# A change to a kernel

A Trainium2 kernel in raw Bass. Each change is traced through the code before it is run; then its result is given, and at the end why.

## The inputs

From the reference program:

~~~python
D_MODEL = 1024
BATCH = 1
SEQ = 1024
DEPTH = 1
DEC_BATCH = 8
DEC_SEQ = 16
PAST_LEN = 1024
CHUNK = 64
A_PAST_CHUNKS = 8
A_BAND = A_PAST_CHUNKS + 1
A_REACH = A_PAST_CHUNKS * CHUNK
N_HEADS_A = 8
HEAD_DIM_A = 64
WIDTH_A = N_HEADS_A * HEAD_DIM_A
REL_CLIP = 128
N_HEADS_B = 4
HEAD_DIM_B = 128
WIDTH_B = N_HEADS_B * HEAD_DIM_B
CONV_W = 4
B_CONV_DIM = 3 * WIDTH_B
N_HEADS_X = 4
HEAD_DIM_X = D_MODEL // N_HEADS_X
N_MEM = 256
D_FF = 2816
EPS = 1e-6
OFF_A = 0
OFF_B = OFF_A + 3 * WIDTH_A
OFF_Z = OFF_B + B_CONV_DIM
OFF_BETA = OFF_Z + WIDTH_B
OFF_DECAY = OFF_BETA + N_HEADS_B
OFF_GATE = OFF_DECAY + N_HEADS_B
N_IN = OFF_GATE + 2 * D_MODEL
kernel_name = 'hybrid_stream_band_attn_gated_delta_step'
~~~

## The kernel

This version passes the check below. Parts that the changes do not touch are left out, as marked.

~~~python
from contextlib import ExitStack
import numpy as np
import concourse.bass as bass
from concourse import mybir
F32 = mybir.dt.float32
F32R = mybir.dt.float32r
ALU = mybir.AluOpType
ACT = mybir.ActivationFunctionType
AX_X = mybir.AxisListType.X
P = 128
D = 1024
KD = D // P
SEQ = 1024
DB, DS = 8, 16
T = SEQ + DB * DS
NT_TILES = T // P
THIRD = T // 3
FF = 2816
NFF = FF // P
HA, DHA, REACH, REL = 8, 64, 512, 128
HB, DHB, CW = 4, 128, 4
HX, DHX, NMEM = 4, 256, 256
WIN = REACH + P
# ... lines 24 to 29 left out
RING = 3
NPS = 4
class Counter:
    def __init__(self, nc, ctx, name):
        self.sem = ctx.enter_context(nc.semaphore(name))
        self.base = 0
        self.at_stage = []
    def at(self, k):
        return self.base + k
# ... lines 39 to 42 left out
def sharing(j, turn):
    return [u for u in range(turn) if slot(u, turn) == slot(j, turn)]
def last_use(j, turn):
    same = sharing(j, turn)
    at = same.index(j)
    return (0, same[at - 1]) if at else (1, same[-1])
def load_units(sp, k, first, turns, turn, at_turn=None, then=None, apart=0):
    def one(i, j):
# ... lines 51 to 53 left out
        sp.dma_start(k.w_raw[slot(j, turn)][:, :], k.units[k.host_unit(k.phase, i, first, j)])\
            .then_inc(k.raw_landed[slot(j, turn)].sem, 16)
# ... lines 56 to 73 left out
    k.ahead = units_ahead(k)
    for j in range(k.ahead):
        users = sharing(j, turn) or [turn - 1]
        sp.wait_ge(k.unit_split.sem, k.unit_split.at(turn * (turns - 1) + users[-1] + 1))
# ... lines 78 to 84 stand in the diff
        s, same = slot(j, turn), sharing(j, turn)
        back, last = last_use(j, turn)
        if not (isinstance(i, int) and i < back):
            used = first if isinstance(i, int) else jobs
            pool.wait_ge(k.dense_done.sem, k.dense_done.at(jobs[-1] * i + (used[last] - jobs[-1] * back)))
        elif left:
            pool.wait_ge(k.dense_done.sem, k.dense_done.at(left[s]))
        pool.wait_ge(k.raw_landed[s].sem, k.raw_landed[s].at(16 * len(same) * i + 16 * (same.index(j) + 1)))
        pool.tensor_tensor(k.w_hi[s][:, :], k.w_raw[s][:, :], k.zero[:, 0:1].to_broadcast([P, D]), ALU.add)\
            .then_inc(k.unit_hi.sem, 1)
        pool.wait_ge(k.unit_hi.sem, k.unit_hi.at(turn * i + (j + 1)))
        pool.tensor_tensor(k.w_lo[s][:, :], k.w_raw[s][:, :], k.w_hi[s][:, :].bitcast(F32),
                           ALU.subtract).then_inc(k.unit_split.sem, 1)
# ... lines 98 to 117 stand in the diff
        if part == 1 and between:
            between()
        for i, (wh, wl, xh, xl) in enumerate(tiles):
            mm = pe.matmul(out, wl if part == 2 else wh, (xl if part == 1 else xh)[:, n0:n1],
# ... lines 122 to 126 left out
    for sig in (k.unit_hi, k.unit_split):
# ... lines 128 to 130 left out
class Stage:
    def __init__(self, k, sync, gpsimd, tensor, scalar, vector):
        self.k, self.number, self.phase, self.first_unit = k, len(k.stages), k.phase, k.next_unit
        self.sync, self.gpsimd, self.tensor, self.scalar, self.vector = sync, gpsimd, tensor, scalar, vector
        for c in k.counters:
            c.at_stage.append(c.base)
        k.stages.append(self)
    def enter(self):
        k = self.k
        for c in k.counters:
# ... lines 141 to 147 stand in the diff
        @block.sync
        def _(sp):
            for s in stages:
                s.enter().sync(sp)
        @block.gpsimd
        def _(pool):
# ... lines 154 to 156 left out
        def _(pe):
# ... lines 158 to 160 left out
        def _(act):
# ... lines 162 to 164 left out
        def _(dve):
            for s in stages:
                s.enter().vector(dve)
class Filler:
    PIECES = 3 * KD
    def __init__(self, main, units, plan, ahead=0, period=None, shift=0, slots=None):
        self.main, self.units, self.plan, self.ahead = main, units, plan, ahead
        self.period, self.shift, self.slots = period or main + units, shift, slots
        self.count = 3 * units
        assert sum(plan) == self.count * self.PIECES, sum(plan)
    def jobs(self):
        return tuple(3 * (u + 1) for u in range(self.main + self.units))
    def products(self, k, pe, i, place, xh, xl):
        turn, per_turn = self.period, 3 * self.period
        slots = self.slots or [slot(u, turn) for u in range(turn)]
        first = sum(self.plan[:place])
        for m in range(first, first + self.plan[place]):
            g, r = 3 * self.main + m // self.PIECES, m % self.PIECES
            u, n, part, c = g // 3, g % 3, r // KD, r % KD
            if r == 0:
                if n == 0:
                    pe.wait_ge(k.unit_split.sem, k.unit_split.at(turn * i + (turn * self.ahead + self.shift + u + 1)))
                pe.wait_ge(k.evacuated.sem, k.evacuated.at(per_turn * i + (per_turn * self.ahead + 3 * self.shift + max(g + 1, 2))))
            w = (k.w_lo if part == 2 else k.w_hi)[slots[u]]
            mm = pe.matmul(k.ps[g % 2][:, 0:THIRD], w[:, c * P:(c + 1) * P],
                           (xl if part == 1 else xh)[:, c, n * THIRD:(n + 1) * THIRD], start=(r == 0),
                           stop=(r == self.PIECES - 1))
            if r == self.PIECES - 1:
                mm.then_inc(k.dense_done.sem, 1)
    def finished(self, place, places=1):
# ... lines 195 to 202 stand in the diff
    hid = nc.alloc_sbuf_tensor_at(name + "_hid", [P, 2, THIRD], F32, offset=work + 20 * T)
    JOBS = 36
# ... lines 205 to 218 stand in the diff
    def tensor(pe):
        def turn(i):
            order = order_of(i)
            for g, (u, n) in enumerate(order):
                if n == 0:
                    pe.wait_ge(k.unit_split.sem, k.unit_split.at(6 * i + (u + 1)))
# ... lines 225 to 228 left out
                if g < NPS:
                    pe.wait_ge(k.x_added.sem, k.x_added.at(24 * i + (g + 1)))
                else:
                    u0, n0 = order[g - NPS]
                    if u0 % 2 == 0:
                        pe.wait_ge(k.gate_ready.sem, k.gate_ready.at(6 * i + (gates_of(i).index((u0 // 2, n0)) + 1)))
                    else:
                        pe.wait_ge(k.gate_used.sem, k.gate_used.at(6 * i + (u0 // 2 * 3 + n0 + 1 + 3)))
# ... lines 237 to 246 stand in the diff
            pe.wait_ge(k.unit_split.sem, k.unit_split.at(6 * i + 6))
            for n in range(3):
                pe.wait_ge(k.h_ready.sem, k.h_ready.at(6 * i + (3 + n + 1)))
                for d in range(KD):
                    if g >= 12 + NPS:
                        pe.wait_ge(k.x_added.sem, k.x_added.at(24 * i + (g - 12 + 1)))
# ... lines 253 to 256 left out
                    tiles = [(k.w_hi[1 + c][:, d * P:(d + 1) * P], k.w_lo[1 + c][:, d * P:(d + 1) * P],
                              h_hi[:, c, :], h_lo[:, c, :]) for c in range(2)]
# ... lines 259 to 274 stand in the diff
            for c, n in gates or gates_of(i):
                g = at[2 * c, n]
                act.wait_ge(k.dense_done.sem, k.dense_done.at(JOBS * i + (g + 1)))
                act.wait_ge(k.gate_used.sem, k.gate_used.at(6 * i + (3 * c + n + 1)))
# ... lines 279 to 288 stand in the diff
            norm.gather(act, 2)
            norm.root(act, 2)
            turn(0, gates_of(0)[0:2])
            norm.upper(act, 2)
        if bias_rows:
            act.wait_ge(k.unit_split.sem, k.unit_split.at(3))
# ... lines 295 to 315 left out
    def vector(dve):
        def hidden(i, first, last):
            at = {un: g for g, un in enumerate(order_of(i))}
            for c in range(2):
                for n in range(3):
# ... lines 321 to 324 left out
                    cols = slice(n * THIRD, (n + 1) * THIRD)
                    dve.wait_ge(k.dense_done.sem, k.dense_done.at(JOBS * i + (g + 1)))
                    dve.wait_ge(k.gate_ready.sem, k.gate_ready.at(6 * i + (gates_of(i).index((c, n)) + 1)))
                    up = k.ps[g % NPS][:, 0:THIRD]
                    dve.tensor_tensor(hid[:, j % 2, :], up, gate[:, n, :], ALU.mult).then_inc(k.hid_made.sem, 1)
# ... lines 330 to 333 left out
                    dve.tensor_tensor(h_lo[:, c, cols], hid[:, j % 2, :], h_hi[:, c, cols].bitcast(F32),
                                      ALU.subtract).then_inc(k.h_ready.sem, 1)
        def turn(i, first=0):
            hidden(i, first, 6)
            g = 12
            for n in range(3):
                for d in range(KD):
                    dve.wait_ge(k.dense_done.sem, k.dense_done.at(JOBS * i + (g + 1)))
                    xs = x[:, d, n * THIRD:(n + 1) * THIRD]
# ... lines 343 to 366 stand in the diff
        sig.base += 6 * turns
    return stage
class NormSignals:
    def __init__(self, k, name):
        self.nsq, self.ntotal = k.counter(name + "_squared"), k.counter(name + "_total")
        self.nparts, self.ngathered = k.counter(name + "_parts"), k.counter(name + "_gathered")
        self.nln, self.nrinv = k.counter(name + "_ln"), k.counter(name + "_rinv")
        self.nscaled, self.nhi = k.counter(name + "_scaled"), k.counter(name + "_upper")
        self.nsplit = [k.counter(f"{name}_lower{h}") for h in range(2)]
        self.nout = [k.counter(f"{name}_stored{b}") for b in range(2)]
class Norm:
    def __init__(self, nc, k, signals, name, x, gains, hi, lo, work, width, cols, squares_at,
                 rinv_at=None, out=None, kept=None):
        self.k, self.s, self.x, self.gains, self.hi, self.lo, self.out = k, signals, x, gains, hi, lo, out
        self.nb, self.width = width // cols, cols
        self.tmp = nc.alloc_sbuf_tensor_at(name + "_tmp", [P, 2, KD, cols], F32, offset=work)
        self.rinv = nc.alloc_sbuf_tensor_at(name + "_rinv", [P, 2, cols], F32,
                                            offset=work + 8 * KD * cols if rinv_at is None else rinv_at)
        self.squares = nc.alloc_sbuf_tensor_at(name + "_squares", [P, KD, (kept or self.nb) * cols], F32, offset=squares_at)
        self.kept = kept or self.nb
    def cols(self, n):
        return slice(n * self.width, (n + 1) * self.width)
    def square_cols(self, n):
        return self.cols(n % self.kept)
    def square(self, act, n, halves=(0, 1)):
        s = self.s
        for h in halves:
# ... lines 394 to 403 stand in the diff
                           start=(c < 4), stop=(c >= 4), tile_position=(0, r))
        mm.then_inc(s.nparts.sem, 1)
    def total(self, pe, n):
        k, s = self.k, self.s
        pe.wait_ge(s.ngathered.sem, s.ngathered.at(n + 1))
        pe.matmul(k.ps[4 + n][:, 0:self.width], k.ones[:, :], self.rinv[:, n % 2, :], start=True, stop=True)\
            .then_inc(s.ntotal.sem, 1)
    def gather(self, act, n):
        k, s = self.k, self.s
        act.wait_ge(s.nparts.sem, s.nparts.at(n + 1))
        if n >= 2:
            act.wait_ge(s.nscaled.sem, s.nscaled.at(2 * (n - 1)))
        act.activation(self.rinv[:, n % 2, :], k.ps[4 + n][:, 0:self.width], ACT.Copy).then_inc(s.ngathered.sem, 1)
    def root(self, act, n):
        k, s = self.k, self.s
        act.wait_ge(s.ntotal.sem, s.ntotal.at(n + 1))
        r = self.rinv[:, n % 2, :]
        act.activation(r, k.ps[4 + n][:, 0:self.width], ACT.Ln, bias=k.eps[:, 0:1], scale=1.0 / (32 * D))\
            .then_inc(s.nln.sem, 1)
        act.wait_ge(s.nln.sem, s.nln.at(n + 1))
        act.activation(r, r, ACT.Exp, scale=-0.5).then_inc(s.nrinv.sem, 1)
    def scale(self, dve, n):
        s, b = self.s, n % 2
        if n >= 2 and self.out is None:
            dve.wait_ge(s.nsplit[0].sem, s.nsplit[0].at(n - 1))
            dve.wait_ge(s.nsplit[1].sem, s.nsplit[1].at(n - 1))
        elif n >= 2:
            dve.wait_ge(s.nout[b].sem, s.nout[b].at(32 * (n // 2)))
        for c in range(KD):
            self.scale_chunk(dve, n, c)
    def scale_chunk(self, dve, n, c):
        s, b = self.s, n % 2
        if c == 0:
            dve.wait_ge(s.nrinv.sem, s.nrinv.at(n + 1))
        mm = dve.scalar_tensor_tensor(out=self.tmp[:, b, c, :], in0=self.x[:, c, self.cols(n)],
                                      scalar=self.gains[:, c:c + 1], in1=self.rinv[:, b, :], op0=ALU.mult, op1=ALU.mult)
        if c % 4 == 3:
            mm.then_inc(s.nscaled.sem, 1)
    def upper(self, act, n, halves=(0, 1)):
        s = self.s
        for h in halves:
            c = slice(4 * h, 4 * h + 4)
            act.wait_ge(s.nscaled.sem, s.nscaled.at(2 * n + h + 1))
            act.activation(self.hi[:, c, self.cols(n)], self.tmp[:, n % 2, c, :], ACT.Copy).then_inc(s.nhi.sem, 1)
# ... lines 448 to 454 left out
    def tensor(self, pe):
        for n in range(self.nb):
            self.sums(pe, n)
            self.total(pe, n)
    def lower_both(self, dve, n):
        self.lower(dve, n, 0)
        self.lower(dve, n, 1)
# ... lines 462 to 473 left out
    def vector(self, dve, both=False):
        for n in range(self.nb):
            self.scale(dve, n)
            if self.out is None:
                self.lower(dve, n, 0)
                if both:
                    self.lower(dve, n, 1)
# ... lines 481 to 483 left out
    def done(self):
        s, nb = self.s, self.nb
        for sig, n in ((s.nsq, 2), (s.nparts, 1), (s.ngathered, 1), (s.ntotal, 1), (s.nln, 1), (s.nrinv, 1), (s.nscaled, 2)):
# ... lines 487 to 493 left out
def last_norm_phase(nc, k, norm):
    def sync(sp):
        for n in range(norm.nb):
            for h in range(2):
                c = slice(4 * h, 4 * h + 4)
                sp.wait_ge(norm.s.nscaled.sem, norm.s.nscaled.at(2 * n + h + 1))
                sp.dma_start(norm.out[:, c, norm.cols(n)], norm.tmp[:, n % 2, c]).then_inc(norm.s.nout[n % 2].sem, 16)
        for b in range(2):
            sp.wait_ge(norm.s.nout[b].sem, norm.s.nout[b].at(32 * len(range(b, norm.nb, 2))))
    def gpsimd(_):
        pass
    def tensor(pe):
        norm.sums(pe, 2)
        norm.total(pe, 2)
    def scalar(act):
        act.wait_ge(k.x_added.sem, k.x_added.at(NPS))
        norm.square(act, 2, (1,))
        norm.gather(act, 2)
        norm.root(act, 2)
    def vector(dve):
        norm.scale(dve, 1)
        norm.scale(dve, 2)
# ... lines 516 to 526 stand in the diff
        self.eps = nc.alloc_sbuf_tensor_at("eps", [P, 1], F32, offset=at + 1024)
        self.zero = nc.alloc_sbuf_tensor_at("zero", [P, 1], F32, offset=at + 1056)
        self.gains = nc.alloc_sbuf_tensor_at("gains", [P, 6 * KD], F32, offset=at + 1088)
        at += 1088 + 6 * KD * 4
        self.w_raw = [nc.alloc_sbuf_tensor_at(f"w_raw{s}", [P, D], F32, offset=at + 4096 * s) for s in range(RING)]
        self.w_hi = [nc.alloc_sbuf_tensor_at(f"w_hi{s}", [P, D], F32R, offset=at + 4096 * (RING + s))
                     for s in range(RING)]
        self.w_lo = [nc.alloc_sbuf_tensor_at(f"w_lo{s}", [P, D], F32R, offset=at + 4096 * (2 * RING + s))
                     for s in range(RING)]
# ... lines 536 to 538 left out
        self.raw_landed = [self.counter(f"raw_landed{s}") for s in range(RING)]
        self.unit_hi, self.unit_split = self.counter("unit_hi"), self.counter("unit_split")
        self.dense_done, self.evacuated = self.counter("dense_done"), self.counter("evacuated", 2)
        self.gate_ready, self.gate_used = self.counter("gate_ready"), self.counter("gate_used", 3)
        self.hid_made, self.h_ready = self.counter("hid_made"), self.counter("h_ready")
        self.x_added = self.counter("x_added", NPS)
        self.norm = [NormSignals(self, f"norm{b}") for b in range(2)]
        self.merged_hi, self.merged_split = self.counter("merged_hi"), self.counter("merged_split")
        self.x_loaded = self.counter("x_loaded")
        self.loaded = self.counter("loaded")
# ... lines 549 to 609 left out
        self.x_landed = [self.counter(f"x_landed{c}") for c in range(KD)]
# ... lines 611 to 626 left out
        self.b_loaded = self.counter("b_loaded")
        self.kv_done, self.s_out, self.yb_stored = (self.counter("kv_done", 1), self.counter("s_out", 48),
# ... lines 629 to 642 stand in the diff
        s = Counter(self.nc, self.ctx, name)
        self.counters.append(s)
# ... lines 645 to 647 left out
class BiasRows:
    def __init__(self, nc, k, work):
        self.k, self.far = k, NBIAS - (2 * REL + 1)
        self.rows = nc.alloc_sbuf_tensor_at("bias_rows", [P, HA, NBIAS], F32, offset=work)
# ... lines 652 to 654 left out
    def spread(self, dve):
        dve.wait_ge(self.k.table_loaded.sem, self.k.table_loaded.at(16))
        dve.tensor_copy(self.rows[:, :, 0:self.far], self.rows[:, :, self.far:self.far + 1]
                        .to_broadcast([P, HA, self.far])).then_inc(self.k.rows_made.sem, 1)
# ... lines 659 to 664 left out
class FirstHead:
    def __init__(self, nc, k, work):
        self.k, self.pad = k, nc.alloc_sbuf_tensor_at("b_pad", [P, 3, T], F32, offset=work)
# ... lines 668 to 679 left out
def attention_phase(nc, k, norm, decay, head, xh, xl, x, x_to, work):
    at = [work]
# ... lines 682 to 687 left out
    at[0] = work + 4 * KD * T
# ... lines 689 to 697 left out
    PAIRS, ND = HA // 2, 2
# ... lines 699 to 705 left out
    STEPS, SAMPLE, FULL = len(TILES), TILES.index(None), 4
# ... lines 707 to 731 left out
        load_units(sp, k, k.next_unit, 1, 7, then=store_x)
# ... lines 733 to 1172 left out
        at = [SBUF_END - 4 * (NM * P + DB) - 3 * 4 * KD * 8 - 32 * 3 - 736 - 3 * 160]
# ... lines 1174 to 1177 left out
        self.k, self.offset = k, at[0]
# ... lines 1179 to 1189 left out
        self.banks, self.raw, self.sums = (k.ps[7], k.ps[2], k.ps[3]), k.ps[7][:, 400:], k.ps[3]
    def load(self, sp):
        k = self.k
        for dst, src in ((self.consts[:], k.b_consts), (self.w8[:], k.w_beta_decay),
                         (self.rate[:], k.a_log.partition_broadcast(P)), (self.dtb[:], k.dt_bias.partition_broadcast(P)),
                         (self.gn[:], k.b_gain)):
# ... lines 1196 to 1212 left out
        for dst, m16, m in ((0, self.upto16, self.upto), (64, self.same16, k.ones[:, :])):
# ... lines 1214 to 1226 left out
    def scalar_behind(self, act):
        k, t2, t3 = self.k, self.t2, self.t3
        act.wait_ge(k.pre.sem, k.pre.at(10))
        act.activation(t2[:], t2[:], ACT.Exp).then_inc(k.pre_act.sem, 1)
        act.wait_ge(k.pre_act.sem, k.pre_act.at(5))
        act.wait_ge(k.pre.sem, k.pre.at(12))
        act.activation(self.per[:, :, 2, :], t3[:], ACT.Exp).then_inc(k.pre_act.sem, 1)
# ... lines 1234 to 1292 left out
    def __init__(self, nc, k, work):
        self.k = k
        def tile(name, t, c, n, dt):
            return nc.alloc_sbuf_tensor_at(name, [P, n, THIRD], dt, offset=work + 4 * (t * T + c * THIRD))
        self.hi = [tile(f"y_a_hi{n}", 0, 4 * n, 4, F32R) for n in range(2)]
        places = ([(5, 0, 3, 0), (7, 0, 1, 3)], [(7, 1, 2, 0), (9, 0, 2, 2)])
        self.raw, self.lo = ([[(c0, n, tile(f"y_a_{kind}{h}{c0}", t, c, n, dt)) for t, c, n, c0 in places[h]]
                              for h in range(2)] for kind, dt in (("raw", F32), ("lo", F32R)))
# ... lines 1301 to 1309 left out
    def upper(self, act, h):
        k = self.k
        act.wait_ge(k.ya_landed[h].sem, k.ya_landed[h].at(64))
        for c0, n, raw in self.raw[h]:
            a = act.activation(self.hi[h][:, c0:c0 + n, :], raw[:, :, :], ACT.Copy)
        a.then_inc(k.third_hi.sem, 1)
# ... lines 1316 to 1318 left out
        for (c0, n, raw), (_, _, lo) in zip(self.raw[h], self.lo[h]):
# ... lines 1320 to 1323 left out
def delta_phase(nc, k, decay, head, branch, xh, xl, work):
    at = [work]
# ... lines 1326 to 1330 left out
        return nc.alloc_sbuf_tensor_at(name, shape, F32, offset=offset)
# ... lines 1332 to 1357 left out
    ND = 2
    LV = 18
    KEYS = 6
    OUT_FROM = 6
    START, GROUP, BEFORE, AFTER, LEVEL = 0, 1, 4, 5, 6
    W = LEVEL + 2 * LV
    STEP, SAMPLE, END, LAST = W + 3, W + 19, W + 21, W + 22
    ZED = 2
    OWN = 1 + KEYS
# ... lines 1367 to 1585 left out
        def square(b, n, src):
            if not isinstance(n, int) or n >= 2:
                act.wait_ge(k.sq_summed.sem, k.sq_summed.at(n - 1))
            act.activation(sq[:, b, :], src, ACT.Square).then_inc(k.squared.sem, 1)
        def root(r, n, src, scale):
            act.wait_ge(k.sq_summed.sem, k.sq_summed.at(n + 1))
            act.activation(r, src[:, 0:THIRD], ACT.Ln, bias=k.eps[:, 0:1], scale=scale)\
                .then_inc(k.lned.sem, 1)
            act.wait_ge(k.lned.sem, k.lned.at(n + 1))
            act.activation(r, r, ACT.Exp, scale=-0.5).then_inc(k.rooted.sem, 1)
# ... lines 1596 to 1711 left out
    def vector(dve):
# ... lines 1713 to 1717 left out
        def finish_output(i, g, part, first=None):
# ... lines 1719 to 1727 left out
        def turn(i, final):
            rounds = 9 * i + KEYS
            first = rounds + (0 if final else KEYS)
# ... lines 1731 to 1849 left out
    for sig, n in ((k.squared, 9), (k.lned, 9), (k.sq_summed, 9), (k.rooted, 9),
# ... lines 1851 to 1856 left out
                   (k.s_final, 1), (k.s_out, 32), (k.o_scaled, 3), (k.o_normed, 3),
                   (k.nt_made, 3), (k.first_mask, 3), (k.s_decayed, 1)):
# ... lines 1859 to 1871 stand in the diff
            pe.wait_ge(k.evacuated.sem, k.evacuated.at(g + 1))
        elif g < 4:
            pe.wait_ge(k.pt_ready.sem, k.pt_ready.at(g - 3))
    def turn_last(self, pe):
        k = self.k
        pe.wait_ge(k.evacuated.sem, k.evacuated.at(2))
        for h in range(2):
            mm = pe.transpose(k.ps[3][:, h * P:(h + 1) * P], self.kv[:, 1, h * P:(h + 1) * P], k.ident[:, :])
        mm.then_inc(k.turned.sem, 1)
# ... lines 1881 to 1912 stand in the diff
            mm.then_inc(k.turned.sem, 1)
        for j in range(UNITS):
# ... lines 1915 to 1938 stand in the diff
            if j < UNITS:
                act.wait_ge(k.dense_done.sem, k.dense_done.at(j + 1))
                act.wait_ge(k.kv_slot[j % 2].sem, k.kv_slot[j % 2].at(32 * (j // 2) + 32))
                act.activation(kv[:, j % 2, :], k.ps[j % 2][:, 0:NMEM], ACT.Copy).then_inc(k.evacuated.sem, 1)
                act.wait_ge(k.evacuated.sem, k.evacuated.at(j + 1 + 2))
                act.dma_start(k.mem_out[j], kv[:, j % 2, :]).then_inc(k.kv_slot[j % 2].sem, 16)
            if j >= 1:
                act.wait_ge(k.turned.sem, k.turned.at(j))
                act.activation(nat[:, (j - 1) % 2, :], k.ps[2 + (j - 1) % 2][:, 0:NMEM], ACT.Copy)\
# ... lines 1948 to 1964 stand in the diff
    for b in range(2):
        k.kv_slot[b].base += 16 * n
# ... lines 1967 to 1971 left out
def merge_phase(nc, k, branch, yh, yl, y_raw, hi, lo, work):
    def pair(name, at):
        return nc.alloc_sbuf_tensor_at(name, [P, 2, THIRD], F32, offset=work + at)
# ... lines 1975 to 1977 left out
    order = job_order(KD)
# ... lines 1979 to 1989 left out
    def done(j):
        return HALVES.index((j, 1)) + 1 if j < FRONT else 2 * j + 2
# ... lines 1992 to 2140 left out
    for sig in (k.merged, k.gated, k.gate_sigmoid, k.merged_hi, k.merged_split):
# ... lines 2142 to 2147 left out
def residual_phase(nc, k, x, xh, xl, tail, o_raw=None, x_from=None, merged=False):
    front = RING if o_raw is not None else 0
    BACK = KD - RING
    order = [(u, n) for n in range(3) for u in range(front)] + [(u, n) for u in range(front, BACK) for n in range(3)] + \
        [(u, n) for n in range(3) for u in range(BACK, KD)]
    SUMMED = {3 * BACK + RING: 0, 3 * BACK + 2 * RING: 1}
# ... lines 2154 to 2156 left out
    left = (-6, 0, -12) if merged else (0, 0, -6 * HX)
# ... lines 2158 to 2231 left out
        for sig in (k.third_hi, k.third_split):
# ... lines 2233 to 2236 left out
    for sig in (k.dense_done, k.x_added):
        sig.base += len(order)
    return stage
def cross_phase(nc, k, norm, xh, xl, o_raw, room1, room2):
    at = {1: room1, 2: room2}
# ... lines 2242 to 2259 left out
    OWN = slice(2 * HX - 2, 2 * HX)
# ... lines 2261 to 2270 left out
        for dst, src in streams(HX - 1):
# ... lines 2272 to 2368 left out
    def scalar(act):
        def evacuate(i, g, ahead):
            u, n = (g // 3, g % 3) if ahead else (g % 2, g // 2)
            act.wait_ge(k.dense_done.sem, k.dense_done.at(6 * i + (6 * ahead + g + 1)))
            act.activation(qn[:, u, n * THIRD:(n + 1) * THIRD], k.ps[g % 2][:, 0:THIRD], ACT.Copy,
                           scale=DHX ** -0.5).then_inc(k.evacuated.sem, 1)
# ... lines 2375 to 2392 left out
        def turn(i, fill):
# ... lines 2394 to 2412 left out
            def copy_o(s):
# ... lines 2414 to 2418 left out
                if fill:
                    act.wait_ge(k.kv_slot[b].sem, k.kv_slot[b].at(16 * (5 - b) * i + (16 * (s // 2) + 32)))
                    dst = oc[:, b]
                else:
                    dst = o_raw[:, OWN, s * P:(s + 1) * P]
# ... lines 2424 to 2527 left out
    for sig, n in ((k.dense_done, 6), (k.evacuated, 6), (k.scored, STEPS), (k.maxed, STEPS), (k.score_read, STEPS),
                   (k.inverted, STEPS), (k.normed, STEPS), (k.turned, STEPS), (k.pt_ready, STEPS), (k.valued, STEPS),
                   (k.o_read, READ), (k.ys_turned, 1), (k.a_loaded, 32), (k.streams_loaded, 80), (k.qbd_ready, 1)):
# ... lines 2531 to 2533 left out
    for sig in (k.third_hi, k.third_split):
# ... lines 2535 to 2543 left out
def by_frame(a):
    return a.rearrange("c p t -> p c t")
def hybrid_layer(nc, io):
    with ExitStack() as ctx:
        k = Core(nc, ctx)
        k.units, k.xt, k.memt, k.gains_dram, k.ident_dram = (io[n] for n in ("units", "xt", "memt", "gains_dram",
                                                                             "ident_dram"))
# ... lines 2551 to 2561 left out
        big = KD * T * 4
        r1 = k.arena
        r2 = r1 + 2 * big
        def split_pair(name, at):
            return (nc.alloc_sbuf_tensor_at(name + "_hi", [P, KD, T], F32R, offset=at),
                    nc.alloc_sbuf_tensor_at(name + "_lo", [P, KD, T], F32R, offset=at + big))
        xh1, xl1 = split_pair("x1", r1)
# ... lines 2569 to 2586 stand in the diff
            def _(dve):
# ... lines 2588 to 2605 stand in the diff
        delta = delta_phase(nc, k, decay, head, branch, xh1, xl1, r2)
        y_raw = nc.alloc_sbuf_tensor_at("y_raw", [P, KD, T], F32, offset=r1 + big)
        merge = merge_phase(nc, k, branch, xh1, xl1, y_raw, xh2, xl2, r2 + 2 * big)
        work = r1 + big
        n3 = norm("n3", x_late, 2, xh2, xl2, r2, r2 + 2 * big, work)
        mix = residual_phase(nc, k, x_late, xh2, xl2, n3, x_from=k.x_dram, merged=True)
        o_raw = nc.alloc_sbuf_tensor_at("o_raw", [P, KD, T], F32, offset=r2 + big)
        cross = cross_phase(nc, k, n3, xh2, xl2, o_raw, work, r2 + 2 * big)
        n4 = norm("n4", x_late, 3, xh2, xl2, work, r2 + 2 * big, work + 24 * T, kept=2)
        wo = residual_phase(nc, k, x_late, xh2, xl2, n4, o_raw)
# ... lines 2616 to 2622 stand in the diff
    return w.reshape(kk // P, P, m // P, P).transpose(2, 1, 0, 3).reshape(m // P, P, kk)
def weight_units(a):
# ... lines 2625 to 2695 left out
~~~

## The check

Each version is built for the chip and then run in the instruction-level simulator with its race detector on. The run must end, and the outputs must be finite and agree with the reference within bounds. A version can fail by a data race, a semaphore race, a deadlock, NaN or inf, wrong values, a read of memory that it has not written, or a refusal by the build. The simulator fills memory that was never written with NaN and refuses most reads of bytes that still belong to an earlier tile.

## Change 1, to the kernel above

~~~diff
--- before.py
+++ after.py
@@ -78,7 +78,7 @@
         sp.dma_start(k.w_raw[j][:, :], k.units[k.host_unit(k.phase + 1, 0, first + turns * turn, j)]).then_inc(k.raw_landed[j].sem, 16)
 def units_ahead(k):
     return min(RING, k.turn_sizes[k.phase + 1]) if k.phase + 1 < len(k.turn_sizes) else 0
-def split_units(pool, k, turns, jobs, first=None, left=None):
+def split_units(pool, k, turns, jobs, first=None, left=None, then=None):
     turn = len(jobs)
     first = first or jobs
     def one(i, j):
@@ -98,20 +98,23 @@
     for j in range(turn):
         if j or not k.split_ahead:
             one(0, j)
+        if then and j == 0:
+            then()
     if turns > 1:
         with pool.Fori(1, turns) as i:
             for j in range(turn):
                 one(i, j)
     k.split_ahead = units_ahead(k) > 0
     if k.split_ahead:
-        users = sharing(0, turn)
-        pool.wait_ge(k.dense_done.sem, k.dense_done.at(jobs[-1] * (turns - 1) + jobs[users[-1]]))
-        pool.wait_ge(k.raw_landed[0].sem, k.raw_landed[0].at(16 * len(users) * turns + 16))
-        pool.tensor_tensor(k.w_hi[0][:, :], k.w_raw[0][:, :], k.zero[:, 0:1].to_broadcast([P, D]), ALU.add)\
-            .then_inc(k.unit_hi.sem, 1)
-        pool.wait_ge(k.unit_hi.sem, k.unit_hi.at(turns * turn + 1))
-        pool.tensor_tensor(k.w_lo[0][:, :], k.w_raw[0][:, :], k.w_hi[0][:, :].bitcast(F32),
-                           ALU.subtract).then_inc(k.unit_split.sem, 1)
+        split_next(pool, k, turns, turn, jobs[-1] * (turns - 1) + jobs[sharing(0, turn)[-1]])
+def split_next(pool, k, turns, turn, done):
+    pool.wait_ge(k.dense_done.sem, k.dense_done.at(done))
+    pool.wait_ge(k.raw_landed[0].sem, k.raw_landed[0].at(16 * len(sharing(0, turn)) * turns + 16))
+    pool.tensor_tensor(k.w_hi[0][:, :], k.w_raw[0][:, :], k.zero[:, 0:1].to_broadcast([P, D]), ALU.add)\
+        .then_inc(k.unit_hi.sem, 1)
+    pool.wait_ge(k.unit_hi.sem, k.unit_hi.at(turns * turn + 1))
+    pool.tensor_tensor(k.w_lo[0][:, :], k.w_raw[0][:, :], k.w_hi[0][:, :].bitcast(F32),
+                       ALU.subtract).then_inc(k.unit_split.sem, 1)
 def product(pe, out, tiles, n0, n1, between=None):
     last = len(tiles) - 1
     for part in range(3):
@@ -141,7 +144,7 @@
             c.base = c.at_stage[self.number]
         k.phase, k.next_unit = self.phase, self.first_unit
         k.ahead = min(RING, k.turn_sizes[self.phase]) if 0 < self.phase < len(k.turn_sizes) else 0
-        k.split_ahead = self.phase > 1
+        k.split_ahead = self.phase > 0
         return self
 def run_stages(nc, *stages):
     with nc.Block() as block:
@@ -195,8 +198,7 @@
         a = sum(self.plan[:place])
         b = sum(self.plan[:place + places])
         return [3 * self.main + g for g in range(self.count) if a < (g + 1) * self.PIECES <= b]
-def ffn_phase(nc, k, name, norm, x, xh, xl, work, tail, bias_rows=None, memory=None):
-    turns = NFF // 2
+def ffn_phase(nc, k, name, norm, x, xh, xl, work, tail, bias_rows=None, memory=None, turns=NFF // 2, start=None):
     h_hi = nc.alloc_sbuf_tensor_at(name + "_h_hi", [P, 2, T], F32R, offset=work)
     h_lo = nc.alloc_sbuf_tensor_at(name + "_h_lo", [P, 2, T], F32R, offset=work + 8 * T)
     gate = nc.alloc_sbuf_tensor_at(name + "_gate", [P, 3, THIRD], F32, offset=work + 16 * T)
@@ -205,14 +207,21 @@
     by_unit = [(u, n) for u in range(4) for n in range(3)]
     by_third = [(u, n) for n in range(3) for u in range(3)] + by_unit[9:]
     LAST = turns - 1
+    SUMMED, TOTAL = ({2: 2}, {0: 1, 3: 2}) if start else ({1: 2}, {2: 2})
     def order_of(i):
         return by_third if norm and isinstance(i, int) and i == 0 else by_unit
     def gates_of(i):
         return [(u // 2, n) for u, n in order_of(i) if u % 2 == 0]
     def sync(sp):
-        load_units(sp, k, k.next_unit, turns, 6)
+        if start:
+            load_units(sp, k, k.next_unit, turns, 6, lambda i: start.load_x(sp, 1), lambda: start.load_rest(sp))
+        else:
+            load_units(sp, k, k.next_unit, turns, 6)
     def gpsimd(pool):
-        if norm:
+        if start:
+            split_units(pool, k, turns, (3, 6, 9, 12, 36, 36), (7, 8, 9, 12, 36, 36), None,
+                        lambda: start.square_other(pool, 1))
+        elif norm:
             split_units(pool, k, turns, (3, 6, 9, 12, 36, 36), (7, 8, 9, 12, 36, 36), (-1, 0, -2))
         else:
             split_units(pool, k, turns, (3, 6, 9, 12, 36, 36), None, (-3, 0, -1))
@@ -237,10 +246,10 @@
                 tiles = [(k.w_hi[u % RING][:, c * P:(c + 1) * P], k.w_lo[u % RING][:, c * P:(c + 1) * P],
                           xh[:, c, :], xl[:, c, :]) for c in range(KD)]
                 mm = product(pe, k.ps[g % NPS][:, 0:THIRD], tiles, n * THIRD, (n + 1) * THIRD,
-                             (lambda: norm.total(pe, 2)) if order is by_third and g == 2 else None)
+                             (lambda: norm.total(pe, TOTAL[g])) if order is by_third and g in TOTAL else None)
                 mm.then_inc(k.dense_done.sem, 1)
-                if order is by_third and g == 1:
-                    norm.sums(pe, 2)
+                if order is by_third and g in SUMMED:
+                    norm.sums(pe, SUMMED[g])
                 if memory and isinstance(i, int) and i == 0 and g == 0:
                     memory.turn_last(pe)
             g = 12
@@ -259,16 +268,23 @@
                     mm = product(pe, k.ps[g % NPS][:, 0:THIRD], tiles, n * THIRD, (n + 1) * THIRD)
                     mm.then_inc(k.dense_done.sem, 1)
                     g += 1
+                    if start:
+                        if n == 0 and d == 4:
+                            tail.sums(pe, 0)
+                        if n == 1 and d == 0:
+                            tail.total(pe, 0)
+                        continue
                     if isinstance(i, int) and i == LAST and n >= 1 and d == 4:
                         tail.sums(pe, n - 1)
                     if isinstance(i, int) and i == LAST and n >= 1 and d == 5:
                         tail.total(pe, n - 1)
-        if memory:
-            memory.norm_split(pe)
+        if start:
+            start.tensor(pe)
         turn(0)
-        with pe.Fori(1, LAST) as i:
-            turn(i)
-        turn(LAST)
+        if LAST:
+            with pe.Fori(1, LAST) as i:
+                turn(i)
+            turn(LAST)
     def scalar(act):
         def turn(i, gates=None):
             at = {un: g for g, un in enumerate(order_of(i))}
@@ -279,10 +295,23 @@
                 act.activation(gate[:, n, :], k.ps[g % NPS][:, 0:THIRD], ACT.Silu).then_inc(k.gate_ready.sem, 1)
         def third_added(n):
             act.wait_ge(k.x_added.sem, k.x_added.at(24 * LAST + NPS + 8 * (n + 1)))
-        if memory:
-            memory.norm_split(act)
         if bias_rows:
+            act.wait_ge(k.dense_done.sem, k.dense_done.at(0))
             bias_rows.load(act)
+        if start:
+            start.scalar(act)
+            turn(0, gates_of(0)[0:1])
+            norm.upper(act, 1)
+            start.wait_x(act, 2)
+            norm.square(act, 2)
+            turn(0, gates_of(0)[1:2])
+            norm.gather(act, 2)
+            norm.root(act, 2)
+            turn(0, gates_of(0)[2:3])
+            norm.upper(act, 2)
+            turn(0, gates_of(0)[3:])
+            start.scalar_behind(act, tail)
+            return
         if norm:
             norm.square(act, 2, (1,))
             norm.upper(act, 1, (1,))
@@ -343,24 +372,39 @@
                     dve.scalar_tensor_tensor(out=xs, in0=k.ps[g % NPS][:, 0:THIRD], scalar=0.5, in1=xs,
                                              op0=ALU.mult, op1=ALU.add).then_inc(k.x_added.sem, 1)
                     g += 1
+                    if start:
+                        if n == 1:
+                            tail.scale_chunk(dve, 0, d)
+                        if n == 2 and d == 2:
+                            tail.lower_both(dve, 0)
+                        continue
                     if isinstance(i, int) and i == LAST and 12 + 13 < g <= 12 + 21:
                         tail.scale_chunk(dve, 0, g - 26)
                         if g == 33 and tail.out is None:
                             tail.lower_both(dve, 0)
-        if norm:
+        if start:
+            start.vector(dve)
+            hidden(0, 0, 1)
+            norm.scale(dve, 2)
+            norm.lower_both(dve, 2)
+        elif norm:
             norm.scale(dve, 2)
             hidden(0, 0, 1)
             norm.lower_both(dve, 2)
         if bias_rows:
             bias_rows.spread(dve)
         turn(0, 1 if norm else 0)
-        with dve.Fori(1, LAST) as i:
-            turn(i)
-        turn(LAST)
+        if LAST:
+            with dve.Fori(1, LAST) as i:
+                turn(i)
+            turn(LAST)
     stage = Stage(k, sync, gpsimd, tensor, scalar, vector)
     units_done(k, turns, 6)
     if norm:
         norm.done()
+    if start:
+        start.done()
+        tail.done()
     k.dense_done.base += JOBS * turns
     k.x_added.base += 24 * turns
     for sig in (k.gate_used, k.gate_ready, k.hid_made, k.h_ready):
@@ -394,10 +438,16 @@
             c = slice(4 * h, 4 * h + 4)
             act.activation(self.squares[:, c, self.square_cols(n)], self.x[:, c, self.cols(n)], ACT.Square)\
                 .then_inc(s.nsq.sem, 1)
-    def sums(self, pe, n):
+    def square_other(self, eng, n, h):
+        c = slice(4 * h, 4 * h + 4)
+        x = self.x[:, c, self.cols(n)]
+        eng.tensor_tensor(self.squares[:, c, self.square_cols(n)], x, x, ALU.mult).then_inc(self.s.nsq.sem, 1)
+    def sums(self, pe, n, both=False):
         k, s = self.k, self.s
+        if both:
+            pe.wait_ge(s.nsq.sem, s.nsq.at(2 * n + 2))
         for c in range(KD):
-            if c % 4 == 0:
+            if c % 4 == 0 and not both:
                 pe.wait_ge(s.nsq.sem, s.nsq.at(2 * n + c // 4 + 1))
             r = 32 * (c % 4)
             mm = pe.matmul(k.ps[4 + n][r:r + 32, 0:self.width], k.ones[:, 0:32], self.squares[:, c, self.square_cols(n)],
@@ -516,11 +566,65 @@
     stage = Stage(k, sync, gpsimd, tensor, scalar, vector)
     norm.done()
     return stage
+class Start:
+    def __init__(self, k, norm, x, mem):
+        self.k, self.norm, self.x, self.mem = k, norm, x, mem
+    def load_x(self, sp, n):
+        c = self.norm.cols(n)
+        sp.dma_start(self.x[:, :, c], by_frame(self.k.xt)[:, :, c]).then_inc(self.k.x_landed[n].sem, 16)
+    def load_rest(self, sp):
+        self.load_x(sp, 2)
+        sp.dma_start(self.mem[:], by_frame(self.k.memt)).then_inc(self.k.x_loaded.sem, 16)
+    def wait_x(self, eng, n):
+        eng.wait_ge(self.k.x_landed[n].sem, self.k.x_landed[n].at(16))
+    def square_other(self, eng, n):
+        s = self.norm.s
+        self.wait_x(eng, n)
+        if n:
+            eng.wait_ge(s.nsq.sem, s.nsq.at(2 * n))
+        self.norm.square_other(eng, n, 1)
+    def tensor(self, pe):
+        self.norm.sums(pe, 0, True)
+        self.norm.total(pe, 0)
+        self.norm.sums(pe, 1, True)
+    def scalar(self, act):
+        act.preload_act_table_set("natural_log_exp_and_others")
+        self.wait_x(act, 0)
+        self.norm.square(act, 0, (0,))
+        self.norm.gather(act, 0)
+        self.norm.root(act, 0)
+        self.wait_x(act, 1)
+        self.norm.square(act, 1, (0,))
+        self.norm.upper(act, 0)
+        self.norm.gather(act, 1)
+        self.norm.root(act, 1)
+    def scalar_behind(self, act, own):
+        k = self.k
+        for sig in self.norm.s.nsplit:
+            act.wait_ge(sig.sem, sig.at(self.norm.nb))
+        act.wait_ge(k.x_loaded.sem, k.x_loaded.at(16))
+        act.preload_act_table_set("natural_log_exp_and_others")
+        own.square(act, 0)
+        own.gather(act, 0)
+        own.root(act, 0)
+        own.upper(act, 0)
+    def vector(self, dve):
+        k = self.k
+        self.square_other(dve, 0)
+        dve.wait_ge(k.loaded.sem, k.loaded.at(0))
+        for n in range(2):
+            self.norm.scale(dve, n)
+            self.norm.lower_both(dve, n)
+    def done(self):
+        k = self.k
+        for n in range(3):
+            k.x_landed[n].base += 16
+        k.x_loaded.base += 16
 class Core:
     def __init__(self, nc, ctx):
         self.nc, self.ctx, self.tokens, self.next_unit = nc, ctx, [], 0
         self.counters, self.stages = [], []
-        self.turn_sizes, self.phase, self.ahead, self.split_ahead = (2 * KD, 6, 7, 6, 4, 5, KD, KD, 2, KD, 6), 0, 0, False
+        self.turn_sizes, self.phase, self.ahead, self.split_ahead = (6, 2 * KD, 6, 7, 6, 4, 5, KD, KD, 2, KD, 6), 0, 0, False
         at = (nc.sbuf_base + 63) // 64 * 64
         self.ones = nc.alloc_sbuf_tensor_at("ones", [P, P], F32, offset=at)
         self.ident = nc.alloc_sbuf_tensor_at("ident", [P, P], F32, offset=at + 512)
@@ -629,14 +733,16 @@
                                                     self.counter("yb_stored", 16))
     def host_unit(self, phase, i, first, j):
         mixers, gates = 2 * KD + 3 * NFF, 2 * KD + 3 * NFF + 28
-        if phase == 2:
+        if phase < 3:
+            return (2 * KD + j, j, 6 * i + (2 * KD + 6 + j))[phase]
+        if phase == 3:
             return mixers + (2, 0, 1, 3, 4, 5, 9)[j]
-        if phase == 3:
+        if phase == 4:
             last = isinstance(i, int) and i == HA // 2 - 2
             return mixers + 6 if last and j == 5 else 7 * i + (mixers + 7 + (0, 1, 3, 4, 5, 9)[j])
-        if phase == 4:
+        if phase == 5:
             return gates + j
-        if phase == 5:
+        if phase == 6:
             return 7 * i + (mixers + 13) if j == 2 else 4 * i + (gates + 4 + (j if j < 2 else j - 1))
         return self.turn_sizes[phase] * i + (first + j)
     def counter(self, name, tokens=0):
@@ -1859,13 +1965,10 @@
         sig.base += n * HB
     return stage
 class MemoryEnd:
-    def __init__(self, nc, k, norm, work):
-        self.k, self.norm = k, norm
+    def __init__(self, nc, k, work):
+        self.k = k
         self.kv = nc.alloc_sbuf_tensor_at("m_kv", [P, 2, NMEM], F32, offset=work)
         self.nat = nc.alloc_sbuf_tensor_at("m_nat", [P, 2, NMEM], F32, offset=work + 8 * NMEM)
-    def norm_split(self, eng):
-        for sig in self.norm.s.nsplit:
-            eng.wait_ge(sig.sem, sig.at(0))
     def bank_free(self, pe, g):
         k = self.k
         if g < 2:
@@ -1881,32 +1984,27 @@
     def stored(self, act):
         for sig in self.k.kv_slot:
             act.wait_ge(sig.sem, sig.at(32))
-def memory_phase(nc, k, own_norm, norm, xh, xl, work, end):
+def memory_phase(nc, k, own_norm, xh, xl, end):
     kv, nat = end.kv, end.nat
-    pe_norm = {3: [lambda pe: norm.sums(pe, 0)], 5: [lambda pe: norm.total(pe, 0), lambda pe: norm.sums(pe, 1)],
-               7: [lambda pe: norm.total(pe, 1), lambda pe: norm.sums(pe, 2)], 9: [lambda pe: norm.total(pe, 2)]}
-    act_norm = {0: [lambda act: norm.square(act, 0)], 1: [lambda act: norm.square(act, 1)],
-                2: [lambda act: norm.square(act, 2)], 4: [lambda act: norm.gather(act, 0)],
-                5: [lambda act: norm.root(act, 0), lambda act: norm.upper(act, 0)], 6: [lambda act: norm.gather(act, 1)],
-                7: [lambda act: norm.root(act, 1), lambda act: norm.upper(act, 1)], 8: [lambda act: norm.gather(act, 2)],
-                9: [lambda act: norm.root(act, 2), lambda act: norm.upper(act, 2)]}
     UNITS = 2 * KD
     def sync(sp):
         load_units(sp, k, k.next_unit, 1, UNITS)
     def gpsimd(pool):
-        for j in range(UNITS):
+        for j in range(1, UNITS):
             s = slot(j, UNITS)
             pool.wait_ge(k.unit_hi.sem, k.unit_hi.at(j + 1))
-            if j >= RING:
-                pool.wait_ge(k.dense_done.sem, k.dense_done.at(last_use(j, UNITS)[1] + 1))
+            pool.wait_ge(k.dense_done.sem, k.dense_done.at(last_use(j, UNITS)[1] + 1 if j >= RING else 0))
             pool.tensor_tensor(k.w_lo[s][:, :], k.w_raw[s][:, :], k.w_hi[s][:, :].bitcast(F32), ALU.subtract)\
                 .then_inc(k.unit_split.sem, 1)
+        split_next(pool, k, 1, UNITS, sharing(0, UNITS)[-1] + 1)
     def tensor(pe):
-        own_norm.tensor(pe)
         for h in range(2):
-            pe.wait_ge(own_norm.s.nsplit[h].sem, own_norm.s.nsplit[h].at(1))
+            pe.wait_ge(own_norm.s.nsplit[h].sem, own_norm.s.nsplit[h].at(0))
+        pe.wait_ge(k.loaded.sem, k.loaded.at(0))
         def turn(j):
             pe.wait_ge(k.evacuated.sem, k.evacuated.at(j + 1 + 2))
+            if j < 2:
+                pe.wait_ge(k.x_added.sem, k.x_added.at(NPS - 1 + j))
             for h in range(2):
                 mm = pe.transpose(k.ps[2 + j % 2][:, h * P:(h + 1) * P], kv[:, j % 2, h * P:(h + 1) * P],
                                   k.ident[:, :])
@@ -1915,24 +2013,21 @@
             s = slot(j, UNITS)
             pe.wait_ge(k.unit_split.sem, k.unit_split.at(j + 1))
             pe.wait_ge(k.evacuated.sem, k.evacuated.at(j + 1))
+            if j < 2:
+                pe.wait_ge(k.x_added.sem, k.x_added.at(NPS - 3 + j))
             tiles = [(k.w_hi[s][:, c * P:(c + 1) * P], k.w_lo[s][:, c * P:(c + 1) * P], xh[:, c, :], xl[:, c, :])
                      for c in range(KD)]
             product(pe, k.ps[j % 2][:, 0:NMEM], tiles, 0, NMEM).then_inc(k.dense_done.sem, 1)
             if j >= 1:
                 turn(j - 1)
-            for step in pe_norm.get(j, []):
-                step(pe)
     def scalar(act):
         def unit_upper(j):
             s = slot(j, UNITS)
             act.wait_ge(k.raw_landed[s].sem, k.raw_landed[s].at(16 * (sharing(j, UNITS).index(j) + 1)))
-            if j >= RING:
-                act.wait_ge(k.dense_done.sem, k.dense_done.at(last_use(j, UNITS)[1] + 1))
+            act.wait_ge(k.dense_done.sem, k.dense_done.at(last_use(j, UNITS)[1] + 1 if j >= RING else 0))
             act.activation(k.w_hi[s][:, :], k.w_raw[s][:, :], ACT.Copy).then_inc(k.unit_hi.sem, 1)
-        own_norm.scalar(act)
-        act.wait_ge(k.x_loaded.sem, k.x_loaded.at(16))
-        for j in range(2):
-            unit_upper(j)
+        act.wait_ge(k.unit_split.sem, k.unit_split.at(1))
+        unit_upper(1)
         for j in range(UNITS + 1):
             if j + 2 < UNITS:
                 unit_upper(j + 2)
@@ -1948,17 +2043,10 @@
                     .then_inc(k.pt_ready.sem, 1)
                 act.wait_ge(k.pt_ready.sem, k.pt_ready.at(j))
                 act.dma_start(k.mem_turned[j - 1], nat[:, (j - 1) % 2, :]).then_inc(k.kv_slot[(j - 1) % 2].sem, 16)
-            for step in act_norm.get(j, []):
-                step(act)
-    def vector(dve):
-        own_norm.vector(dve, both=True)
-        dve.wait_ge(k.x_loaded.sem, k.x_loaded.at(16))
-        norm.vector(dve, both=True)
+    def vector(_):
+        pass
     stage = Stage(k, sync, gpsimd, tensor, scalar, vector)
-    own_norm.done()
-    norm.done()
     units_done(k, 1, UNITS)
-    k.x_loaded.base += 16
     n = UNITS
     for sig in (k.dense_done, k.evacuated, k.turned, k.pt_ready):
         sig.base += n
@@ -2569,18 +2657,19 @@
         xh2, xl2 = split_pair("x2", r2)
         x_early = nc.alloc_sbuf_tensor_at("x_early", [P, KD, T], F32, offset=r2)
         x_late = nc.alloc_sbuf_tensor_at("x_late", [P, KD, T], F32, offset=r1)
-        mem = nc.alloc_sbuf_tensor_at("mem", [P, KD, NMEM], F32, offset=r2 + big)
-        mh, ml = (nc.alloc_sbuf_tensor_at(n, [P, KD, NMEM], F32R, offset=r2 + big + 4 * KD * NMEM * (1 + j))
-                  for j, n in enumerate(("mem_hi", "mem_lo")))
+        room = r2 + big + 23 * T
+        unit = 4 * KD * NMEM
+        mem = nc.alloc_sbuf_tensor_at("mem", [P, KD, NMEM], F32, offset=room + 24 * T)
+        ml, mh = (nc.alloc_sbuf_tensor_at(n, [P, KD, NMEM], F32R, offset=room + unit * (1 + j))
+                  for j, n in enumerate(("mem_lo", "mem_hi")))
         def gain(n):
             return k.gains[:, n * KD:(n + 1) * KD]
         with nc.Block() as block:
             @block.sync
             def _(sp):
-                for dst, src in ((mem[:], by_frame(k.memt)), (k.gains[:], k.gains_dram), (k.ident[:], k.ident_dram)):
+                sp.dma_start(x_early[:, :, 0:THIRD], by_frame(k.xt)[:, :, 0:THIRD]).then_inc(k.x_landed[0].sem, 16)
+                for dst, src in ((k.gains[:], k.gains_dram), (k.ident[:], k.ident_dram)):
                     sp.dma_start(dst, src).then_inc(k.loaded.sem, 16)
-                sp.dma_start(x_early[:], by_frame(k.xt)).then_inc(k.x_loaded.sem, 16)
-                sp.wait_ge(k.loaded.sem, k.loaded.at(48))
                 for s, n in k.tokens:
                     sp.sem_inc(s.sem, n)
             @block.vector
@@ -2588,18 +2677,18 @@
                 dve.memset(k.ones[:, :], 1.0)
                 dve.memset(k.eps[:, :], EPS)
                 dve.memset(k.zero[:, :], 0.0)
-        k.loaded.base += 48
+        k.loaded.base += 32
         def norm(name, x, n, hi, lo, squares_at, work, rinv_at=None, out=None, kept=None):
             return Norm(nc, k, k.norm[(int(name[1]) - 1) % 2], name, x, gain(n), hi, lo, work, T, THIRD, squares_at, rinv_at, out, kept)
-        work = r2 + big + 12 * KD * NMEM
-        n1 = norm("n1", x_early, 0, xh1, xl1, r1, work + 16 * NMEM)
-        memory_end = MemoryEnd(nc, k, n1, r2 + big + 49 * T)
-        memory = memory_phase(nc, k, Norm(nc, k, k.norm[1], "nm", mem, gain(4), mh, ml, work + 16 * NMEM, NMEM, NMEM,
-                                          r2 + big + 4 * KD * NMEM),
-                              n1, mh, ml, work, memory_end)
         work = r2 + big
-        n2 = norm("n2", x_early, 1, xh1, xl1, r1, work + 23 * T)
-        ffn1 = ffn_phase(nc, k, "f1", None, x_early, xh1, xl1, work, n2, BiasRows(nc, k, work + 23 * T), memory_end)
+        n1 = norm("n1", x_early, 0, xh1, xl1, r1, room)
+        own = Norm(nc, k, k.norm[1], "nm", mem, gain(4), mh, ml, room, NMEM, NMEM, room + 2 * unit, room + 3 * unit)
+        start = Start(k, n1, x_early, mem)
+        begin = ffn_phase(nc, k, "f0", n1, x_early, xh1, xl1, work, own, None, None, 1, start)
+        memory_end = MemoryEnd(nc, k, room + 24 * T)
+        memory = memory_phase(nc, k, own, mh, ml, memory_end)
+        n2 = norm("n2", x_early, 1, xh1, xl1, r1, room)
+        ffn1 = ffn_phase(nc, k, "f1", None, x_early, xh1, xl1, work, n2, BiasRows(nc, k, room), memory_end, NFF // 2 - 1)
         decay, head = Decay(nc, k), FirstHead(nc, k, r2)
         attention = attention_phase(nc, k, n2, decay, head, xh1, xl1, x_early, k.x_dram, r2)
         branch = BranchA(nc, k, r2)
@@ -2616,7 +2705,7 @@
         n5 = norm("n5", x_late, 5, None, None, r2, r2 + 2 * big, work + 24 * T, out=by_frame(k.y_out))
         ffn2 = ffn_phase(nc, k, "f2", n4, x_late, xh2, xl2, work, n5)
         last = last_norm_phase(nc, k, n5)
-        run_stages(nc, memory, ffn1, attention, delta, merge, mix, cross,
+        run_stages(nc, begin, memory, ffn1, attention, delta, merge, mix, cross,
                    wo, ffn2, last)
 def stationary(w):
     kk, m = w.shape
~~~

### Trace

1. Hunks in order.
   - `split_units` gains `then`, and its tail becomes `split_next`.
   - `enter` sets `split_ahead` for phase > 0.
   - `ffn_phase` gains `turns` and `start`, new `SUMMED`/`TOTAL` places, a one-turn path on every engine and `tail` work for the memory norm.
   - `Norm` gains `square_other` and `sums(both)`.
   - `Start` is new, with `x_landed[0..2]`, `x_loaded` and `nsq`.
   - `turn_sizes` and `host_unit` shift by one phase.
   - `memory_phase` loses its norms and gains waits on `x_added`, `loaded` and `unit_split`.
   - The layout now has `room`, `ml`, `mh`, `mem`, `own` and `memory_end`; the first block drops its `loaded` wait.

2. Units. Phase 0 reads 16..21, phase 1 reads 0..15, and phase 2 reads `6 * i + 22 + j` for i = 0..9, so 22..81. The total is 82 = 16 + 66, so the later `first` and `mixers` values do not move. The turn-size list has 12 entries for 11 stages, shifted consistently.

3. Do the `w_hi` slots in begin have their waits? Units 0..2 have `left=None` and no earlier user. Units 3, 4 and 5 wait for dense_done 7, 8 and 9. In `by_third`, unit 0 is last used at g=6, unit 1 at g=7 and unit 2 at g=8, so these counts match. `split_next` waits for `jobs[3]` = 12, the last job of unit 3, and for raw_landed[0] at 32+16. Both are right.

4. Memory weights. Pool already made unit 0 (`unit_hi` base+1). Act waits `unit_split.at(1)` before `unit_upper(1)`, so its increments follow Pool's. Slots 1 and 2 held the down units until job 36, and `dense_done.at(0)` is 36. Pool then takes j=1..15, and each `unit_hi.at(j + 1)` is met only by Act's jth copy. After the loop `unit_hi` is 16 and `split_next` raises it to 17 = `at(17)`. The `slot` lines are left out. The existing `left=(-3, 0, -1)` points to slot 0's last user being job 13, and `sharing(0, UNITS)[-1] + 1` follows whatever `slot` says. ffn1 then skips `one(0, 0)`.

5. Can `nsq` be met by the wrong increments? For n=0, Act half 0 and DVE half 1 give 2, and PE waits for 2. Act's n=1 square follows `gather(0)`, which needs `nparts` 1 and so `nsq` 2. Pool's n=1 square waits for 2. PE waits for 4. Act's n=2 squares follow `root(1)`, after 4. Every threshold has one possible set of increments.

6. Squares lie at r1 under xh1 with the same shape. `upper(n)` overwrites third n only after `ntotal(n+1)`, which the sums precede. Pool's read of x in third 1 is ordered before DVE's add through sums, gather, root and scale.

7. Deadlock in begin, first trips. PE does sums 0, total 0, sums 1, then g=0 on third 0. `total(1)` inside g=0 needs `gather(1)`, which needs only sums 1 and `upper(0)`. Act takes gate (0,0), then `upper(1)`, whose `nscaled` 4 comes from DVE `scale(1)` after `nrinv` 2. PE's sums 2 after g=2 need Act's square 2, which has no later dependence on PE. Act's second gate (1,0) waits `gate_used.at(4)`: 3 tokens plus the hidden (0,0). DVE now runs `hidden(0, 0, 1)` before `scale(dve, 2)`, and `root(2)` stands behind that gate. The old order would have made a cycle; the new one does not. `total(2)` at g=3 needs `ngathered` 3, which comes before `root(2)`.
   Middle: g=8 waits `gate_used.at(5)`, given by hidden (0,1) after `lower_both(2)`, and `upper(2)` follows gate (0,1), whose job is g=3. No cycle here.
   Last: g=16 is n=0, d=4 and runs own sums, whose squares follow the remaining gates. `total` comes after g=20. DVE's first `scale_chunk` waits `nrinv` after adding g=20, by which time PE has what it needs to go on. `lower_both` at n=2, d=2 follows all eight chunks.

8. Do the loads stop Pool? Pool waits `x_landed[1]` between units 0 and 1, and `load_x(1)` is the `at_turn` argument. Loads of units 4 and 5 need splits 2 and 3, so issuing it after them would hang. The lines that call `at_turn` and `then` are left out, so this stays an open risk and not a finding.

9. Bytes from room, with T=1152. n1 tmp is 0..24576 and n1 rinv ends at 27648. own tmp half 0 is 0..8192, ml 8192..16384, mh and squares 16384..24576, own rinv 24576..26624, mem 27648..35840. Act writes own squares only after both `nsplit` reach 3, so n1's tmp is finished with. mh overwrites the squares after `ntotal`. DVE's own tmp writes follow `nrinv`. f0's hid ends at 22.67T, below 23T.

10. kv and nat lie over mem. Act's first kv write needs memory job 1, for which PE waited `nsplit.at(0)`, after DVE's last read of mem. Bias rows at room overlay mh and ml; Act waits `dense_done.at(0)` before its load, so the memory products are over. NBIAS is not printed, so the distance to kv (27648 bytes) cannot be summed.

11. PSUM. Begin's jobs 32..35 leave banks 0..3 with DVE. `x_added` base is 24 with 4 tokens, so `at(1)` = 25 means 21 adds, job 32, bank 0. Job 1 waits `at(2)`, and the turns into banks 2 and 3 wait `at(3)` and `at(4)`. All match, as the Trainium skill's PSUM page asks with its rule of guarding by bank × quadrant. Own sums in bank 4 come long after `root(0)` read it.

12. Removed waits. `norm_split` in ffn1 guarded n1's halves; PE has used all three thirds in begin, though the lines with those waits (225-228) are left out. `loaded` is 32, and DVE (gains) and PE (ident) each wait `at(0)` = 32. `x_landed` and `x_loaded` bases rise by 16 in `done`. The eps, ones and zero memsets stay in the closed block.

13. Space. The highest new byte is r2 + 32T + 23T + 24T + 8192 = r2 + 99200. n4's tmp already ends at r2 + 64T + 24576 = r2 + 98304, so the growth over a printed extent is 896 bytes. The constants and rings take 1280 + 36864 = 38144, and r2 is 73728 further, giving 211072 plus the base against 212992 for 208 KiB. The base and lines 536-538 are not printed, so the total cannot be closed. It may fit.

14. Operands. Pool and DVE squares are SBUF fp32 multiplies, with no PSUM on Pool. `own` and n2 share `k.norm[1]`, and `tail.done()` separates them.

15. No printed line yields a fault. The riskiest new access is the reuse of n1's tmp for the memory norm's squares, closed by the `nsplit` waits in `scalar_behind`. The remaining doubt is the unseen place of `at_turn` and the 1.9 KB of room less the base. The expected result is a pass.

Verdict before the run: it passes the check (chance of passing: 77 in 100).

### Result

The version passed the check. It also gave the right result on a Trainium2 chip.

## Why change 1 passed

A near version failed with a semaphore race:

~~~text
SemaphoreRace: Activation (I-12679) increments semaphore 103:unit_hi from 7 to 8 and is not ordered after Pool (I-742)'s wait for it >= 7, which can be met by Pool (I-740) (incremented it to 7) and also by this update: on hardware the wait may pass after either.
~~~

From that version to this one:

~~~diff
--- before.py
+++ after.py
@@ -2027,4 +2027,5 @@
             act.wait_ge(k.dense_done.sem, k.dense_done.at(last_use(j, UNITS)[1] + 1 if j >= RING else 0))
             act.activation(k.w_hi[s][:, :], k.w_raw[s][:, :], ACT.Copy).then_inc(k.unit_hi.sem, 1)
+        act.wait_ge(k.unit_split.sem, k.unit_split.at(1))
         unit_upper(1)
         for j in range(UNITS + 1):
~~~

The delicate place is the handover of `unit_hi` from Pool to Activation. At the end of begin, `split_next` computes memory unit 0. Pool raises `unit_hi` from 6 to 7, waits for 7, then writes `w_lo[0]` and raises `unit_split` to 7. Memory's first Activation copy, `unit_upper(1)`, raises the same `unit_hi` to 8. Its own waits, `raw_landed[1]` and `dense_done.at(0)`, depend on neither Pool instruction.

The near version lacked `act.wait_ge(k.unit_split.sem, k.unit_split.at(1))`. The message names that pair: Activation's 7 to 8 was not ordered after Pool's wait for 7. It was not ordered after Pool's increment to 7 either, so that wait could be met by Pool's own increment or by Activation's. In the passing version `at(1)` is 6 + 1 = 7. Only the `w_lo[0]` subtraction, issued behind Pool's wait, supplies that value, so Activation increments after the wait has passed.

For later units Pool waits for `unit_hi.at(j + 1)`, and Activation alone raises the counter to it. The last `split_next` starts after Pool has waited for 16, relative to the stage base, when Activation has no copy left, so 17 is Pool's. Begin sits before memory, so the counter really changes owner here. Whether the near version would go wrong on a chip is not run.

The trace in hindsight. The forecast was right. Step 4 decided it: "Act waits `unit_split.at(1)` before `unit_upper(1)`" is exactly the line that the near version lacked. It did not spell out that Pool's wait for the same value was the thing to protect, and step 15 named the tmp reuse as riskiest instead.



Step 4 (`slot`), step 8 (`at_turn`), step 10 (NBIAS), step 12 (PE's waits for the thirds) and step 13 (the base) rested on left-out lines. The result settles that the build found space, that the loads caused no hang and that the checker found no overlap fault in this version; it does not show how those lines read.

To carry over. When a change makes one engine prepare the first item of the next stage on a counter that another engine then increments, check that the second engine's first increment is ordered after the first engine's wait on that counter, or after the increments which that wait counts, not merely that the values add up.
